# A change to a kernel

A Trainium2 kernel in raw Bass. Each change is traced through the code before it is run; then its result is given, and at the end why.

## The inputs

From the reference program:

~~~python
D_MODEL = 1024
BATCH = 1
SEQ = 512
DEPTH = 2
D_MIX = D_MODEL
CHUNK = 128
A_GROUPS = 4
A_WIDTH = D_MIX // 4
A_HEAD = A_WIDTH // A_GROUPS
B_GROUPS = 4
B_WIDTH = D_MIX // 4
CONV_W = 3
C_HEADS = 4
C_WIDTH = D_MIX // 2
C_HEAD = C_WIDTH // C_HEADS
ROPE_BASE = 10000.0
D_PROJ = 2 * A_WIDTH + 3 * B_WIDTH + 4 * C_WIDTH
D_FF = 2816
MACARON = 0.5
EPS = 1e-6
N_EVEN = (DEPTH + 1) // 2
N_ODD = DEPTH // 2
POOL_DIM = D_MODEL // 2
POOL_WINDOWS = (2, 4, 8, 16)
N_POOL_GROUPS = len(POOL_WINDOWS)
POOL_GROUP_DIM = POOL_DIM // N_POOL_GROUPS
MLA_HEADS = 8
QK_NOPE_DIM = 64
QK_ROPE_DIM = 32
QK_DIM = QK_NOPE_DIM + QK_ROPE_DIM
V_HEAD_DIM = 64
Q_LORA_RANK = 256
KV_LORA_RANK = 128
Q_BLOCK = 128
EVEN_IN_DIM = POOL_DIM + Q_LORA_RANK + KV_LORA_RANK + QK_ROPE_DIM
EVEN_MIX_DIM = POOL_DIM + MLA_HEADS * V_HEAD_DIM
LRU_WIDTH = D_MODEL
LRU_HEADS = 4
LRU_HEAD_DIM = LRU_WIDTH // LRU_HEADS
CONV_WIDTH = 4
LRU_C = 8.0
MEM_TOKENS = 256
MEM_HEADS = 4
RMS_EPS = 1e-6
def setup_inputs(seed=0):
    out = dict(first_inputs(seed))
    for name, value in second_inputs(seed + 1).items():
        if name != "x":
            out[name + "_2"] = value
    return out
def setup_inputs(seed=0):
    import zlib
    import numpy as np
    out = dict(_drawn_inputs(seed))
    spreads = {}
    factors = {'ev_norm_2': 4.138,
     'ev_pool_scale_2': 4.693,
     'ev_q_norm_2': 8.0,
     'ev_kv_norm_2': 8.0,
     'od_norm_2': 4.72,
     'od_b_rgate_2': 8.0,
     'od_b_igate_2': 8.0,
     'xa_norm_x_2': 8.0,
     'xa_norm_mem_2': 8.0,
     'ffn_norm_2': 3.138,
     'final_norm_2': 2.792}
    for name, (base, spread) in spreads.items():
        noise = np.random.default_rng([zlib.crc32(name.encode()), seed]).standard_normal(out[name].shape)
        drawn = base * np.exp(spread * noise) if base else spread * noise
        out[name] = __import__('jax').numpy.asarray(drawn.astype(out[name].dtype))
    for name, factor in factors.items():
        out[name] = (out[name] * factor).astype(out[name].dtype)
    return out
~~~

## The kernel

This version passes the check below. Parts that the changes do not touch are left out, as marked.

~~~python
from contextlib import ExitStack
import numpy as np
import concourse.bass as bass
from concourse import mybir
F32 = mybir.dt.float32
F32R = mybir.dt.float32r
I32 = mybir.dt.int32
ALU = mybir.AluOpType
ACT = mybir.ActivationFunctionType
AX = mybir.AxisListType
P = 128
SEQ = 512
D = 1024
KD = D // P
NB = SEQ // P
D_FF = 2816
KF = D_FF // P
DEPTH = 2
EPS = 1e-6
# ... lines 20 to 22 left out
MEM = 256
NEG = -1e30
# ... lines 25 to 27 left out
MLA_HEADS = 8
NOPE = 64
ROPE = 32
QK = NOPE + ROPE
XH = 4
# ... lines 33 to 36 left out
M2_STAGE = 6
# ... lines 38 to 40 left out
def column_plan():
    layer = {}
    at = 0
# ... lines 44 to 48 left out
    rest = {}
    at = 0
# ... lines 51 to 53 left out
        rest[name] = at
# ... lines 55 to 58 left out
def unit_order():
# ... lines 60 to 67 left out
    def memory(a):
        for h in range(XH):
            out.extend((kind, a, h, j) for kind in ("xq", "xk", "xv") for j in range(2))
        out.extend(("xo", a, m) for m in range(KD))
    for l in range(DEPTH):
        ffn(2 * l)
# ... lines 74 to 80 stand in the diff
    for i2 in range(2):
        out.extend(("m3x", 2 * i2 + e, j) for e in range(2) for j in range(2))
        for e in range(2):
            out.append(("m3w", 2 * i2 + e))
# ... lines 85 to 89 left out
U = unit_order()
NU = len(U)
SHARED = {
    "m1_vector": "ga ws rot_table centred centring z0 vinv vn hinv ret_n ret_g y1h y1 rot_c rot_s rot_in rope vT gg sm "
# ... lines 94 to 104 stand in the diff
    "xa_scalar": "mroot Vh exp3 pt3",
    "xa_tensor": "msum xvturn score3 turn3 pv3",
    "m3_vector": "lam series cut xp0 hc xp cv3_first cv3 xl la ix w_raw w m3ga drive scan gated y4h y4",
    "m3_scalar": "lam_exp xh sig tanh decayed a2 mult gelu3",
# ... lines 109 to 119 left out
    def tick(self, name, *event, by=1):
        of = SEMAPHORE.get(name, name)
        self.counts[of] = self.counts.get(of, 0) + by
        self.values[(name, *event)] = self.counts[of]
        return self.handle(of), by
    def at(self, name, *event):
        return self.handle(SEMAPHORE.get(name, name)), self.known[(name, *event)] if self.known else 1
class Memory:
    def __init__(self, nc, ctx):
        self.nc = nc
        self.stack = ctx
        sb = self.sb
        self.x = sb("x", KD * SEQ)
        self.gxh, self.gxl = sb("gxh", KD * SEQ, F32R), sb("gxl", KD * SEQ, F32R)
        self.raw = [sb(f"raw{r}", UNIT) for r in range(SLOTS)]
        self.whi = [sb(f"whi{r}", UNIT, F32R) for r in range(SLOTS)]
        self.wlo = [sb(f"wlo{r}", UNIT, F32R) for r in range(SLOTS)]
# ... lines 137 to 142 stand in the diff
        self.bank = [ctx.enter_context(nc.psum_tensor(f"bank{n}", [P, 512], F32)) for n in range(8)]
        self.f = [self.ffn_tiles(f) for f in range(6)]
        self.m1 = [self.mixer1_tiles(l) for l in range(DEPTH)]
        self.m2 = self.mixer2_tiles()
        self.xa = [self.memory_tiles(a) for a in range(2)]
        self.m3 = self.mixer3_tiles()
    def sb(self, name, cols, dt=F32):
        return self.stack.enter_context(self.nc.sbuf_tensor(name, [P, cols], dt))
# ... lines 151 to 173 left out
    def mixer2_tiles(self):
        outer = self.stack
        with ExitStack() as st:
            self.stack = st
            out = self.group("m2", [
# ... lines 179 to 191 stand in the diff
        return self.scoped(f"xa{a}", [
            ("yh", KD * SEQ, F32R), ("yl", KD * SEQ, F32R), ("mem", KD * MEM, F32), ("mh", KD * MEM, F32R),
            ("ml", KD * MEM, F32R), ("Rm", MEM, F32), ("Qh", 2 * SEQ, F32), ("Kh", 2 * MEM, F32), ("VT", 2 * MEM, F32),
# ... lines 195 to 205 left out
    def rc(self, name, j=0, n=1):
        return self.rcol[:, RCOL[name] + j:RCOL[name] + j + n]
    def lc(self, l, name, j=0, n=1):
        return self.lcols[l][:, LCOL[name] + j:LCOL[name] + j + n]
def seq(t, k, n=SEQ):
    return t[:, k * n:(k + 1) * n]
# ... lines 212 to 221 left out
    name, at = {6: ("xax", 0), 7: ("ffn", 0), 8: ("od", 0), 9: ("xax", 8), 10: ("ffn", 8), 11: ("final2", 0)}[i]
    return lambda m: M.rc(name, at + m)
LENS = [SEQ - P * i for i in range(NB)]
OFFS = [sum(LENS[:i]) for i in range(NB)]
ROW_AT = [P * i * (i + 1) // 2 for i in range(NB + 1)]
WIDE = [(i + 1) * P for i in range(NB)]
COL_AT = [ROW_AT[NB] - P * (NB - j) * (NB - j + 1) // 2 for j in range(NB)]
TURN_BANK = (4, 5, 7, 4)
def tensor_program(pe, S, M):
    bank = M.bank
    holds = {}
    ring = [0]
    def claim(b, *emptied):
        if b in holds:
            pe.wait_ge(*S.at(*holds[b]))
        holds[b] = emptied
        return bank[b]
    def next_bank(*emptied):
        ring[0] += 1
        return claim((ring[0] - 1) % 4, *emptied)
# ... lines 242 to 257 left out
    def product3(out, u, cols, h, l, first, last):
        hi, lo = M.whi[u % SLOTS], M.wlo[u % SLOTS]
        pe.matmul(out, hi[:, cols], h, start=first, stop=False)
        pe.matmul(out, hi[:, cols], l, start=False, stop=False)
        return pe.matmul(out, lo[:, cols], h, start=False, stop=last)
    def open_unit(key):
        u = U[key]
        pe.wait_ge(*S.at("hi", u))
        pe.wait_ge(*S.at("lo", u))
        return u
    def total(emptied, of, n=SEQ):
        b = claim(7, *emptied)
        return pe.matmul(b[:, 0:n], M.ones[:, :], of, start=True, stop=True)
# ... lines 271 to 290 left out
        i, T = F_STAGE[f], M.f[f]
# ... lines 292 to 298 left out
    def mixer1(l):
        i, T = M1_STAGE[l], M.m1[l]
# ... lines 301 to 319 left out
        for h in range(C_HEADS):
# ... lines 321 to 328 left out
            for n in range(NB):
                mm = pe.matmul(seq(b4, n, P), seq(T["vT"], n, P), T["centring"][:, :], start=True, stop=True)
# ... lines 331 to 334 left out
            for n, (b, o) in enumerate(((5, 0), (6, 0), (7, 0), (7, 256))):
                if n < 3:
                    claim(b, "sm", l, h, min(n, 2) if n < 2 else 3)
                mm = pe.matmul(bank[b][:, o:o + LENS[n]], seq(T["kr"], n, P), T["qr"][:, n * P:SEQ], start=True, stop=True)
# ... lines 339 to 341 left out
            for n in range(NB):
                pe.wait_ge(*S.at("sm", l, h, n))
                mm = pe.matmul(b4[:, n * P:SEQ], seq(T["vtok"], n, P), T["sm"][:, OFFS[n]:OFFS[n] + LENS[n]],
# ... lines 345 to 354 left out
        for j in range(2):
            b = claim(4 + j, "gbias", l, j)
            pe.wait_ge(*S.at("vtg", l, j))
            for k in range(2):
                for n in range(NB):
                    c = j * SEQ + n * P + k * 64
                    mm = pe.matmul(b[k * 64:k * 64 + 64, n * P:(n + 1) * P], T["vtg"][:, c:c + 64],
                                   seq(T["ws"], 2 * j + k, P), start=True, stop=True)
            mm.then_inc(*S.tick("gmix", l, j))
        for j in range(2):
            project(("m1", l, 20 + 3 * j), next_bank("cg", l, j)[:, :])
            project(("m1", l, 21 + 3 * j), next_bank("z", l, j)[:, :])
            project(("m1", l, 22 + 3 * j), next_bank("cy", l, j)[:, :])
        residual(i, [("o1", l, m) for m in range(KD)], [(seq(T["yh"], k), seq(T["yl"], k)) for k in Y_ORDER],
                 [("y1", l, k) for k in Y_ORDER])
# ... lines 370 to 388 stand in the diff
        for h in range(MLA_HEADS):
            b = next_bank("knope", h)
            product3(b[0:64, :], u, slice(h * 64, (h + 1) * 64), T["ch2"][:, :], T["cl2"][:, :], True, True).then_inc(
                *S.tick("kv_up", h))
        for n in range(NB):
            b = claim(4 + n % 2, "V", n)
            ts = slice(n * P, (n + 1) * P)
            wide = slice(4 * P, 8 * P)
            pe.matmul(b[:, :], T["ch2"][:, ts], M.whi[u % SLOTS][:, wide], start=True, stop=False)
# ... lines 398 to 409 stand in the diff
            u = open_unit(("qup", half))
            for e in range(4):
                b = next_bank(*(("rot_a", half), ("rot_b", half), ("qnope", half, 1), ("qnope", half, 3))[e])
                for k in range(2):
# ... lines 414 to 429 stand in the diff
            pe.wait_ge(*S.at("pn2", h, NB - 1))
            for j in range(NB):
                b = claim(TURN_BANK[j], "pt2", h, j)
                for i in range(j, NB):
                    tr = pe.transpose(seq(b, i - j, P), T[f"pr{n}"][:, ROW_AT[i] + j * P:ROW_AT[i] + (j + 1) * P],
                                      M.ident[:, :])
                tr.then_inc(*S.tick("turn2", h, j))
# ... lines 437 to 446 stand in the diff
        for h in range(MLA_HEADS):
            if h + 1 < MLA_HEADS:
                scores(h + 1)
# ... lines 450 to 455 left out
    def memory(a):
        i, T = XA_STAGE[a], M.xa[a]
# ... lines 458 to 480 left out
        def scores(h):
            for j in range(2):
                pe.wait_ge(*S.at("Qh", a, h, j))
                pe.wait_ge(*S.at("Kh", a, h, j))
            for n in range(NB):
                b = claim(4 + n // 2, "exp3", a, h, n + 1) if n % 2 == 0 else b
                for j in range(2):
                    mm = pe.matmul(seq(b, n % 2, MEM), T["Qh"][:, j * SEQ + n * P:j * SEQ + (n + 1) * P],
                                   seq(T["Kh"], j, MEM), start=j == 0, stop=j == 1)
                if n % 2:
                    mm.then_inc(*S.tick("score3", a, h, n // 2))
# ... lines 492 to 518 left out
    def mixer3():
        T = M.m3
        def gate_products(h):
# ... lines 522 to 524 left out
            for o in range(4):
                b = claim(4 + o, "sig", h, o)
                for k in range(2):
                    mm = product3(b[:, :], u, slice((2 * o + k) * P, (2 * o + k + 1) * P), seq(T[f"xh{n}"], k),
# ... lines 529 to 556 left out
def scalar_program(act, S, M, T_in):
    bank = M.bank
# ... lines 559 to 566 left out
    def ahead(key):
        split_hi(U[key] + AHEAD)
    def root(i):
        act.wait_ge(*S.at("sum", i))
        act.wait_ge(*(S.at("rstd", i - 1) if i else S.at("blocks")))
        act.activation(M.sd[:, :], bank[7][:, :], ACT.Sqrt, bias=EPS, scale=1.0 / D).then_inc(*S.tick("root", i))
    def residual(i, keys):
        per = len(keys) // KD
        for m in range(KD):
            for j in range(per):
                ahead(keys[m * per + j])
# ... lines 578 to 583 stand in the diff
            act.wait_ge(*S.at(f"x_tile{m}"))
            act.activation(seq(M.gxh, m), seq(M.x, m), ACT.Copy, scale=M.rc("first", m)).then_inc(
                *S.tick("gxh_act", m))
# ... lines 587 to 590 left out
        i, T = F_STAGE[f], M.f[f]
# ... lines 592 to 601 left out
    def mixer1(l):
        i, T = M1_STAGE[l], M.m1[l]
# ... lines 604 to 648 left out
        for j in range(2):
            act.wait_ge(*S.at("gturn", l, j))
            act.activation(seq(T["vtg"], j), bank[6 + j][:, :], ACT.Copy).then_inc(*S.tick("vtg", l, j))
        for n in range(20, 26):
            ahead(("m1", l, n))
        residual(i, [("o1", l, m) for m in range(KD)])
# ... lines 655 to 714 stand in the diff
            act.wait_ge(*S.at("latent", j))
        for half in range(2):
            ahead(("qup", half))
            for e in range(4):
                h, b, rows = half * 4 + e, bank[q_bank(half, 2 + e // 2)], slice(e % 2 * 64, e % 2 * 64 + 64)
                if e % 2 == 0:
                    act.wait_ge(*S.at("q_up", half, 2) if e == 0 else S.at("used", U[("qup", half)]))
                act.activation(T["Q"][0:64, h * SEQ:(h + 1) * SEQ], b[rows, :], ACT.Copy).then_inc(
                    *S.tick("qnope", half, e))
            act.wait_ge(*S.at("rot_q", half))
            for e in range(4):
# ... lines 726 to 731 stand in the diff
            act.wait_ge(*S.at("mx2", h))
            if h > 1:
                act.wait_ge(*S.at("turn2", h - 2, NB - 1))
            for i in range(NB):
                act.activation(T[f"pr{n}"][:, ROW_AT[i]:ROW_AT[i] + WIDE[i]], bank[i][:, 0:WIDE[i]], ACT.Exp,
                               bias=T[f"mx{n}"][:, i:i + 1], scale=scale, accum_out=T[f"sums{n}"][:, i:i + 1]).then_inc(
# ... lines 738 to 752 left out
    def memory(a):
        i, T = XA_STAGE[a], M.xa[a]
# ... lines 755 to 758 left out
        scale = (D // XH) ** -0.5
# ... lines 760 to 774 left out
        def exponentials(h):
# ... lines 776 to 778 left out
            for s in range(2):
                act.wait_ge(*S.at("mx3", a, h, s))
                for e in range(2):
                    m = 2 * s + e
                    act.activation(seq(T[f"pr{n}"], m, MEM), seq(bank[4 + s], e, MEM), ACT.Exp,
                                   bias=T[f"mx{n}"][:, m:m + 1], scale=scale,
# ... lines 785 to 800 left out
        T = M.m3
# ... lines 802 to 881 left out
class Ring:
    def __init__(self):
        self.n = 0
    def next(self):
        self.n += 1
        return (self.n - 1) % 4
    def many(self, n):
        return [self.next() for _ in range(n)]
def bank_plan():
    ring, out = Ring(), {}
# ... lines 892 to 908 left out
        residual(F_STAGE[2 * l + 1])
    out["c", 2], out["rk"], out["c", 0], out["c", 1] = ring.many(4)
    out["ub", 0], out["ub", 1], out["ub", 2] = 4, 5, 6
# ... lines 912 to 922 stand in the diff
            ffn(4)
            residual(F_STAGE[4])
            for h in (0, 2):
# ... lines 926 to 943 left out
def p_bank(j):
    return BANK["pool", j]
def q_bank(half, e):
    return BANK["q", half, e]
def vector_program(dve, S, M):
    bank = M.bank
    def at_bank(*key):
        return bank[BANK[key]]
    def rstd(i):
        dve.wait_ge(*S.at("root", i))
        dve.reciprocal(M.R[:, :], M.sd[:, :]).then_inc(*S.tick("rstd", i))
    def used(*key):
        return S.at("used", U[key])
    def residual(i, last, scale):
# ... lines 958 to 966 stand in the diff
                dve.wait_ge(*S.at("x", i - 1, m))
            else:
                dve.wait_ge(*S.at(f"x_tile{m}"))
            dve.scalar_tensor_tensor(M.xs[:, :], at_bank("xs", i, m)[:, :], scale, seq(M.x, m), ALU.mult,
                                     ALU.add).then_inc(*S.tick("xs", i, m))
            dve.wait_ge(*S.at("xs", i, m))
            dve.tensor_scalar(seq(M.gxh, m), M.xs[:, :], gain(m), None, ALU.mult).then_inc(*S.tick("gxh", i, m))
            dve.tensor_scalar(seq(M.x, m), M.xs[:, :], 1.0, None, ALU.mult).then_inc(*S.tick("x", i, m))
            dve.wait_ge(*S.at("gxh", i, m))
            dve.scalar_tensor_tensor(seq(M.gxl, m), M.xs[:, :], gain(m), seq(M.gxh, m).bitcast(F32), ALU.mult,
# ... lines 977 to 982 stand in the diff
            dve.wait_ge(*S.at("gxh_act", m))
            dve.scalar_tensor_tensor(seq(M.gxl, m), seq(M.x, m), M.rc("first", m), seq(M.gxh, m).bitcast(F32), ALU.mult,
                                     ALU.subtract).then_inc(*S.tick("gx", -1, m))
    def ffn(f):
        i, T = F_STAGE[f], M.f[f]
# ... lines 988 to 1008 left out
    def mixer1(l):
        i, T = M1_STAGE[l], M.m1[l]
        def split(src, tile):
            dve.tensor_scalar(seq(T["yh"], tile), src, 1.0, None, ALU.mult).then_inc(*S.tick("y1h", l, tile))
            dve.wait_ge(*S.at("y1h", l, tile))
            dve.tensor_tensor(seq(T["yl"], tile), src, seq(T["yh"], tile).bitcast(F32), ALU.subtract).then_inc(
                *S.tick("y1", l, tile))
# ... lines 1016 to 1101 left out
        for j in range(2):
            dve.wait_ge(*S.at("gmix", l, j))
            bias = seq(T["bs"], j, P)[:, None, :].to_broadcast([P, NB, P])
# ... lines 1105 to 1141 left out
    def mixer2():
        T = M.m2
        tmp, Rn = M.xs, M.sq
        angle, whole, rsin = T["rcos"][:, :], tmp[:, :], T["rsin"][:, :]
        TWO_PI = 2 * np.pi
# ... lines 1147 to 1154 stand in the diff
        dve.tensor_scalar(whole, angle, 1.0 / TWO_PI, 12582912.0, ALU.mult, ALU.add).then_inc(*S.tick("angle", 2))
        dve.wait_ge(*S.at("angle", 2))
        dve.tensor_scalar(whole, whole, -12582912.0, None, ALU.add).then_inc(*S.tick("angle", 3))
        for n, part in enumerate((p1, p2, p3)):
            dve.wait_ge(*S.at("angle", 3 + n))
            dve.scalar_tensor_tensor(angle, whole, -part, angle, ALU.mult, ALU.add).then_inc(*S.tick("angle", 4 + n))
        dve.wait_ge(*S.at("angle", 6))
        dve.tensor_scalar(rsin, angle, 3.141592, -3.141592, ALU.min, ALU.max).then_inc(*S.tick("angle", "rsin"))
        dve.tensor_scalar(angle, angle, float(np.pi / 2), None, ALU.add).then_inc(*S.tick("angle", 7))
        dve.wait_ge(*S.at("angle", 7))
        dve.tensor_scalar(whole, angle, float(np.pi), -TWO_PI, ALU.is_gt, ALU.mult).then_inc(*S.tick("angle", 8))
        dve.wait_ge(*S.at("angle", 8))
        dve.tensor_tensor(angle, angle, whole, ALU.add).then_inc(*S.tick("angle", 9))
        dve.wait_ge(*S.at("angle", 9))
        dve.tensor_scalar(angle, angle, 3.141592, -3.141592, ALU.min, ALU.max).then_inc(*S.tick("angle", "rcos"))
# ... lines 1170 to 1191 stand in the diff
        dve.wait_ge(*S.at("rk"))
        dve.wait_ge(*S.at("sin", "rcos"))
        dve.wait_ge(*S.at("rope_table"))
        dve.tensor_tensor(tmp[64:96, :], rk[96:P, :], T["rsin"][96:P, :], ALU.mult).then_inc(*S.tick("rk_s"))
        dve.wait_ge(*S.at("rk_s"))
        dve.tensor_tensor(rk[64:96, :], rk[64:96, :], T["rcos"][64:96, :], ALU.mult).then_inc(*S.tick("rk_c"))
        dve.wait_ge(*S.at("rk_c"))
        dve.tensor_tensor(rk[64:96, :], rk[64:96, :], tmp[64:96, :], ALU.add).then_inc(*S.tick("rk_turned"))
        for j in range(2):
            dve.wait_ge(*used("m2", 2 + j))
            dve.tensor_tensor(seq(T["Q"], 4 + j), at_bank("c", j)[:, :], Rn[:, :], ALU.mult).then_inc(*S.tick("c", j))
        for j in range(2):
            dve.wait_ge(*S.at("csq2", j))
        dve.tensor_tensor(T["ub1"][:, 0:SEQ], T["ub1"][:, 0:SEQ], T["ub2"][:, 0:SEQ], ALU.add).then_inc(*S.tick("cadd"))
        dve.wait_ge(*S.at("kr2"))
        dve.wait_ge(*S.at("kvroot"))
        dve.reciprocal(rk, M.sd[:, :]).then_inc(*S.tick("kv_rstd"))
        dve.wait_ge(*S.at("kv_rstd"))
        dve.scalar_tensor_tensor(seq(T["Q"], 6), seq(T["Q"], 6), M.rc("kvn"), rk, ALU.mult, ALU.mult).then_inc(
            *S.tick("cn", 2))
        dve.wait_ge(*S.at("cn", 2))
        dve.wait_ge(*S.at("qroot"))
        dve.reciprocal(rk, M.sd[:, :]).then_inc(*S.tick("q_rstd"))
        dve.wait_ge(*S.at("q_rstd"))
        for j in range(2):
            dve.scalar_tensor_tensor(seq(T["Q"], 4 + j), seq(T["Q"], 4 + j), M.rc("qn", j), rk, ALU.mult,
                                     ALU.mult).then_inc(*S.tick("cn", j))
        for j in (2, 0, 1):
            dve.wait_ge(*S.at("ch", j))
            dve.tensor_tensor(T[f"cl{j}"][:, :], seq(T["Q"], 4 + j), T[f"ch{j}"][:, :].bitcast(F32),
                              ALU.subtract).then_inc(*S.tick("latent", j))
        dve.wait_ge(*S.at("qsum"))
        for j in range(3):
            dve.memset(T[f"ub{j}"][:, 0:16], 0.0).then_inc(*S.tick("pads"))
        def pooled_lo(j):
            dve.wait_ge(*S.at("pooled_hi", j))
            dve.tensor_tensor(seq(T["yl"], j), seq(T["Q"], j), seq(T["yh"], j).bitcast(F32), ALU.subtract).then_inc(
                *S.tick("pooled", j))
        for j in range(4):
            dve.wait_ge(*used("m2", 4 + j))
            dve.wait_ge(*(S.at("pool_in", j - 1) if j else S.at("pads")))
            dve.tensor_tensor(T["ub0"][:, 16:], at_bank("ub", j)[:, :], Rn[:, :], ALU.mult).then_inc(*S.tick("ub", j))
# ... lines 1234 to 1242 left out
            pooled = seq(T["Q"], j)
            dve.scalar_tensor_tensor(pooled, src[:, 16:], 1.0 / n, T["ub0"][:, 16:], ALU.mult, ALU.subtract).then_inc(
                *S.tick("win", j, "mean"))
            dve.tensor_tensor(tmp[:, 0:16], src[:, 16:32], seq(T["inv"], j, 16), ALU.mult).then_inc(
                *S.tick("win", j, "head"))
            dve.wait_ge(*S.at("win", j, "head"))
            dve.tensor_tensor(pooled[:, 0:16], tmp[:, 0:16], T["ub0"][:, 16:32], ALU.subtract).then_inc(
                *S.tick("pool_in", j))
# ... lines 1251 to 1261 stand in the diff
            if half:
                dve.wait_ge(*S.at("qr", 3))
            dve.tensor_tensor(rot, bank[q_bank(half, 0)][:, :], T["rcos"][:, :], ALU.mult).then_inc(
                *S.tick("rot_a", half))
            dve.wait_ge(*S.at("q_up", half, 1))
            dve.tensor_tensor(tmp[:, :], bank[q_bank(half, 1)][:, :], T["rsin"][:, :], ALU.mult).then_inc(
# ... lines 1268 to 1296 stand in the diff
                dve.reduce_max(T[f"mx{n}"][:, i:i + 1], bank[i][:, 0:WIDE[i]], AX.X).then_inc(*S.tick("mx2_raw", h, i))
            dve.wait_ge(*S.at("mx2_raw", h, NB - 1))
            dve.tensor_scalar(T[f"mx{n}"][:, :], T[f"mx{n}"][:, :], -scale, None, ALU.mult).then_inc(*S.tick("mx2", h))
# ... lines 1300 to 1306 left out
                dve.tensor_scalar(rows, rows, T[f"sums{n}"][:, i:i + 1], None, ALU.mult).then_inc(*S.tick("pn2", h, i))
# ... lines 1308 to 1314 left out
        def keep_pair(pair):
            tile = 4 + pair
            dve.wait_ge(*S.at("yf", 2 * pair + 1))
            dve.tensor_scalar(seq(T["yh"], tile), yf[:, :], 1.0, None, ALU.mult).then_inc(*S.tick("y2h", tile))
# ... lines 1319 to 1330 stand in the diff
            if h:
                keep_values(h - 1)
            if h and h % 2 == 0:
# ... lines 1334 to 1337 left out
            dve.scalar_tensor_tensor(seq(M.x, j), seq(M.x, j), M.rc("final1", j), M.R[:, :], ALU.mult,
                                     ALU.mult).then_inc(*S.tick("x_scaled", j))
        residual(M2_STAGE, lambda m: ("o2", m), 1.0)
    def memory(a):
        i, T = XA_STAGE[a], M.xa[a]
        scale = (D // XH) ** -0.5
# ... lines 1344 to 1349 left out
        sq = T["pr0"]
        dve.wait_ge(*S.at("msq", a, 1))
        dve.tensor_tensor(sq[:, :], sq[:, :], T["pr1"][:, :], ALU.add).then_inc(*S.tick("msq", a, 2))
# ... lines 1353 to 1413 left out
                dve.tensor_scalar(seq(T["yh"], tile), T["yt"][:, :], 1.0, None, ALU.mult).then_inc(*S.tick("y3h", a, tile))
                dve.wait_ge(*S.at("y3h", a, tile))
                dve.tensor_tensor(seq(T["yl"], tile), T["yt"][:, :], seq(T["yh"], tile).bitcast(F32),
                                  ALU.subtract).then_inc(*S.tick("y3", a, tile))
# ... lines 1418 to 1426 left out
        T = M.m3
        rstd(M3_STAGE)
        lam, e, w, hc, sp8, cut = M.rc("lam", 0, 8), T["lt"][:, 0:8], T["lt"][:, 8:16], T["hc"], T["sp8"], T["cut"]
# ... lines 1430 to 1458 left out
        dve.tensor_copy(cut[:, :], T["pos"][:, :]).then_inc(*S.tick("cut", 0))
        dve.wait_ge(*S.at("cut", 0))
        dve.tensor_scalar(cut[:, :], cut[:, :], 0.0, 256.0, ALU.is_equal, ALU.mult).then_inc(*S.tick("cut", 1))
# ... lines 1462 to 1527 left out
                dve.tensor_scalar(seq(T["yh"], h * 2 + j), seq(T["t"], j), 1.0, None, ALU.mult).then_inc(
                    *S.tick("y4h", h * 2 + j))
            for j in range(2):
                dve.wait_ge(*S.at("y4h", h * 2 + j))
                dve.tensor_tensor(seq(T["yl"], h * 2 + j), seq(T["t"], j), seq(T["yh"], h * 2 + j).bitcast(F32),
                                  ALU.subtract).then_inc(*S.tick("y4", h * 2 + j))
# ... lines 1534 to 1559 left out
        dve.tensor_tensor(M.lc(l, "next", 0, 8), M.lc(l, "next", 0, 8), M.lc(l, "next_too", 0, 8), ALU.mult).then_inc(
            *S.tick("gains"))
# ... lines 1562 to 1578 left out
def pool_program(pool, S, M):
    for name, t in (("ones", M.ones), ("blocks", M.blocks), ("causal", M.causal)):
        pool.memset(t[:, :], 1.0).then_inc(*S.tick("fill", name))
    pool.memset(M.ident[:, :], 0.0).then_inc(*S.tick("fill", "ident"))
# ... lines 1583 to 1588 stand in the diff
        r = u % SLOTS
        pool.wait_ge(*S.at("hi", u))
        pool.tensor_tensor(M.wlo[r][:, :], M.raw[r][:, :], M.whi[r][:, :].bitcast(F32), ALU.subtract).then_inc(
# ... lines 1592 to 1603 left out
        S, M = Signals(nc, ctx, known), Memory(nc, ctx)
# ... lines 1605 to 1610 left out
def m_tiles(w):
    k, m = w.shape
    return w.reshape(k // P, P, m // P, P).transpose(2, 1, 0, 3).reshape(m // P, P, k)
# ... lines 1614 to 1617 left out
def stream(i):
# ... lines 1619 to 1638 left out
    pw = np.concatenate([i["ev_pool_w_2"][0].transpose(1, 0, 2).reshape(P, 512), zero[0][:, 0:512]], 1)
    q = i["ev_w_q_up_2"][0].reshape(2, P, MLA_HEADS, QK)
    plain, rotary, swapped = q[..., 0:64], q[..., 64:96], np.concatenate([q[..., 80:96], q[..., 64:80]], -1)
    q_units = []
    for h in (0, 4):
        t = [a.reshape(2, P, P) for a in (rotary[:, :, h:h + 4], swapped[:, :, h:h + 4],
# ... lines 1645 to 1651 stand in the diff
        per = [[q[2 * h:2 * h + 2], kv[2 * h:2 * h + 2], kv[8 + 2 * h:10 + 2 * h]] for h in range(XH)]
        return [t for p in per for t in p] + [m_tiles(i["xa_w_o_2"][l])]
    def ffn(l):
# ... lines 1655 to 1668 left out
def tables():
    half = P // 2
    pos = np.arange(SEQ, dtype=np.float32)
    inv = (10000.0 ** (-np.arange(half) / half)).astype(np.float32)
    ang = (inv[:, None] * pos[None, :]).astype(np.float64)
    cos = np.concatenate([np.cos(ang)] * 2).astype(np.float32)
    sin = np.concatenate([np.sin(ang), -np.sin(ang)]).astype(np.float32)
# ... lines 1676 to 1685 left out
def kernel(**inputs):
# ... lines 1687 to 1689 left out
    cos, sin, decay, invcnt, consts = tables()
# ... lines 1691 to 1708 left out
    def program(known):
        nc = bacc.Bacc("TRN2", target_bir_lowering=False, num_devices=1)
        T_in = {k: nc.dram_tensor(k, a.shape, mybir.dt.from_np(a.dtype), kind="ExternalInput").ap()
                for k, a in arrays.items()}
        T_in["outT"] = nc.dram_tensor("outT", (D, SEQ), F32, kind="ExternalOutput").ap()
# ... lines 1714 to 1718 left out
~~~

## The check

Each version is built for the chip and then run in the instruction-level simulator with its race detector on. The run must end, and the outputs must be finite and agree with the reference within bounds. A version can fail by a data race, a semaphore race, a deadlock, NaN or inf, wrong values, a read of memory that it has not written, or a refusal by the build. The simulator fills memory that was never written with NaN and refuses most reads of bytes that still belong to an earlier tile.

## Change 1, to the kernel above

~~~diff
--- before.py
+++ after.py
@@ -74,7 +74,7 @@
         mixer1(l)
         ffn(2 * l + 1)
     out.extend(("m2", n) for n in range(8))
-    out.extend([("kvup",), ("poolw",), ("qup", 0), ("qup", 1)])
+    out.extend([("kvup",), ("qup", 0), ("qup", 1), ("poolw",)])
     out.extend(("o2", m) for m in range(KD))
     memory(0)
     ffn(4)
@@ -94,11 +94,11 @@
                  "sg ret gbias gm cg cg2 z cv cvR cy",
     "m1_scalar": "gelu csq vroot hroot vtok silu1 rsq vtg",
     "m1_tensor": "mean var hvar vturn score1 inner gturn gmix",
-    "m2_vector": "angle rope_table total Rn c rk rk_s rk_c rk_turned cadd kv_rstd cn q_rstd latent pads pooled ub win "
-                 "pool_in pool_lo rot_a rot_b rot_q off x_scaled",
-    "m2_scalar": "sin fsq Rn_root csq2 kr2 kvroot qroot ch pooled_hi knope V pool_hi qnope qr",
-    "m2_tensor": "fsum kvsum qsum kv_up q_up turned_mask",
-    "attend_vector": "Qs Vs mask2 mx2_raw mx2 recip2 pn2 yf y2h y2",
+    "m2_vector": "acc2 angle rope_table Rn c rk rk_s rk_c rk_turned cadd kv_rstd cn q_rstd latent pads pooled ub win "
+                 "pool_in pool_lo rot_a rot_b rot_q x_scaled",
+    "m2_scalar": "sq2 sin Rn_root csq2 kr2 kvroot qroot ch pooled_hi knope V pool_hi qnope qr",
+    "m2_tensor": "fsum kvsum qsum kv_up q_up",
+    "attend_vector": "mask2 mx2_raw mx2 recip2 pn2 yf y2h y2",
     "attend_scalar": "exp2 pt2",
     "attend_tensor": "score2 turn2 pv2",
     "xa_vector": "msq macc mgxh mgx Qh m_rstd Kh VT mx3_raw mx3 recip3 pn3 yt y3h y3",
@@ -137,6 +137,7 @@
         self.R, self.acc = sb("R", SEQ), sb("acc", SEQ)
         self.sq, self.xs, self.sd = sb("sq", SEQ), sb("xs", SEQ), sb("sd", SEQ)
         self.ones, self.ident = sb("ones", P), sb("ident", P)
+        self.epsilons, self.later = sb("epsilons", P), sb("later", P)
         self.lcols = [sb(f"lcol{l}", LCOL["all"]) for l in range(DEPTH)]
         self.rcol = sb("rcol", RCOL["all"])
         self.blocks, self.causal = sb("blocks", P), sb("causal", P)
@@ -179,13 +180,11 @@
                 ("yh", KD * SEQ, F32R), ("yl", KD * SEQ, F32R), ("Q", MLA_HEADS * SEQ, F32), ("K", MLA_HEADS * SEQ, F32),
                 ("V", NB * SEQ, F32)])
             out |= self.scoped("m2", [
-                ("rcos", SEQ, F32), ("rsin", SEQ, F32), ("ch0", SEQ, F32R), ("ch1", SEQ, F32R), ("ch2", SEQ, F32R),
-                ("cl0", SEQ, F32R), ("cl1", SEQ, F32R), ("cl2", SEQ, F32R), ("pos", SEQ, I32), ("ub0", SEQ + 16, F32),
-                ("ub1", SEQ + 16, F32), ("ub2", SEQ + 16, F32), ("inv", 4 * 16, F32)])
+                ("ub1", SEQ + 16, F32), ("ub2", SEQ + 16, F32), ("inv", 4 * 16, F32), ("ch2", SEQ, F32R), ("cl2", SEQ, F32R), ("ub0", SEQ + 16, F32), ("rcos", SEQ, F32), ("rsin", SEQ, F32),
+                ("ch0", SEQ, F32R), ("ch1", SEQ, F32R), ("cl0", SEQ, F32R), ("cl1", SEQ, F32R)])
             out |= self.scoped("m2", [
-                ("Qs0", SEQ, F32), ("Qs1", SEQ, F32), ("Vs0", NB * NOPE, F32), ("Vs1", NB * NOPE, F32),
-                ("pr0", 10 * P, F32), ("pr1", 10 * P, F32), ("pt0", 10 * P, F32), ("pt1", 10 * P, F32), ("mx0", NB, F32),
-                ("mx1", NB, F32), ("sums0", NB, F32), ("sums1", NB, F32), ("off", P, F32)])
+                ("pr0", 10 * P, F32), ("mx0", NB, F32), ("mx1", NB, F32), ("sums0", NB, F32), ("sums1", NB, F32),
+                ("pr1", 10 * P, F32), ("pt0", 10 * P, F32), ("pt1", 10 * P, F32)])
         self.stack = outer
         return out
     def memory_tiles(self, a):
@@ -370,19 +369,22 @@
     def mixer2():
         T = M.m2
         project(("m2", 0), next_bank("c", 2)[:, :], M2_STAGE)
+        pe.wait_ge(*S.at("acc", M2_STAGE - 1, KD - 1))
+        pe.wait_ge(*S.at("acc2", KD - 1))
+        b = claim(6, "Rn_root")
+        pe.matmul(b[:, :], M.ones[:, :], M.R[:, :], start=True, stop=False)
+        pe.matmul(b[:, :], M.epsilons[:, :], M.acc[:, :], start=False, stop=True).then_inc(*S.tick("fsum"))
         norm(M2_STAGE)
         project(("m2", 1), next_bank("rk")[:, :])
         project(("m2", 2), next_bank("c", 0)[:, :])
+        pe.wait_ge(*S.at("csq2", 2))
+        total(("kvroot",), T["ub0"][:, 0:SEQ]).then_inc(*S.tick("kvsum"))
         project(("m2", 3), next_bank("c", 1)[:, :])
         project(("m2", 4), claim(4, "ub", 0)[:, :])
-        pe.wait_ge(*S.at("total", 2))
-        total(("Rn", 0), seq(T["K"], 0)).then_inc(*S.tick("fsum"))
+        pe.wait_ge(*S.at("cadd"))
+        total(("qroot",), T["ub1"][:, 0:SEQ]).then_inc(*S.tick("qsum"))
         project(("m2", 5), claim(5, "ub", 1)[:, :])
         project(("m2", 6), claim(6, "ub", 2)[:, :])
-        pe.wait_ge(*S.at("csq2", 2))
-        total(("kvroot",), T["ub0"][:, 0:SEQ]).then_inc(*S.tick("kvsum"))
-        pe.wait_ge(*S.at("cadd"))
-        total(("qroot",), T["ub1"][:, 0:SEQ]).then_inc(*S.tick("qsum"))
         project(("m2", 7), next_bank("ub", 3)[:, :])
         u = open_unit(("kvup",))
         pe.wait_ge(*S.at("latent", 2))
@@ -398,12 +400,6 @@
             pe.matmul(b[:, :], T["ch2"][:, ts], M.wlo[u % SLOTS][:, wide], start=False, stop=False)
             mm = pe.matmul(b[:, :], T["cl2"][:, ts], M.whi[u % SLOTS][:, wide], start=False, stop=True)
             mm.then_inc(*S.tick("kv_up", MLA_HEADS + n) if n < NB - 1 else S.tick("used", u))
-        u = open_unit(("poolw",))
-        for j in range(4):
-            b = next_bank("pool_lo", j)
-            pe.wait_ge(*S.at("pooled", j))
-            mm = product3(b[:, :], u, slice(j * P, (j + 1) * P), seq(T["yh"], j), seq(T["yl"], j), True, True)
-        mm.then_inc(*S.tick("used", u))
         for j in (0, 1):
             pe.wait_ge(*S.at("latent", j))
         for half in range(2):
@@ -414,16 +410,17 @@
                     mm = product3(b[:, :], u, slice((2 * e + k) * P, (2 * e + k + 1) * P), T[f"ch{k}"][:, :],
                                   T[f"cl{k}"][:, :], k == 0, k == 1)
                 mm.then_inc(*S.tick("q_up", half, e) if e < 3 else S.tick("used", u))
-        b = claim(7, "off")
-        pe.transpose(b[:, 0:P], M.causal[:, :], M.ident[:, :]).then_inc(*S.tick("turned_mask"))
-        for h in range(MLA_HEADS):
+        u = open_unit(("poolw",))
+        for j in range(4):
+            b = next_bank("pool_lo", j)
+            pe.wait_ge(*S.at("pooled", j))
+            mm = product3(b[:, :], u, slice(j * P, (j + 1) * P), seq(T["yh"], j), seq(T["yl"], j), True, True)
+        mm.then_inc(*S.tick("used", u))
+        def scores(h):
             pe.wait_ge(*S.at("qr", h))
-        def scores(h):
-            n = h % 2
-            pe.wait_ge(*S.at("Qs", h))
             for i in range(NB):
                 b = claim(i, "exp2", h, i)
-                pe.matmul(b[:, 0:WIDE[i]], T[f"Qs{n}"][0:QK, i * P:WIDE[i]],
+                pe.matmul(b[:, 0:WIDE[i]], T["Q"][0:QK, h * SEQ + i * P:h * SEQ + WIDE[i]],
                           T["K"][0:QK, h * SEQ:h * SEQ + WIDE[i]], start=True, stop=True).then_inc(*S.tick("score2", h, i))
         def turn(h):
             n = h % 2
@@ -437,10 +434,9 @@
         def values(h):
             n = h % 2
             b = claim(6, "yf", h)
-            pe.wait_ge(*S.at("Vs", h))
             for j in range(NB):
                 pe.wait_ge(*S.at("pt2", h, j))
-                mm = pe.matmul(b[0:64, j * P:SEQ], seq(T[f"Vs{n}"], j, NOPE),
+                mm = pe.matmul(b[0:64, j * P:SEQ], T["V"][:, j * SEQ + h * NOPE:j * SEQ + (h + 1) * NOPE],
                                T[f"pt{n}"][:, COL_AT[j]:COL_AT[j] + SEQ - j * P], start=j == 0, stop=j == NB - 1)
             mm.then_inc(*S.tick("pv2", h))
         scores(0)
@@ -578,6 +574,9 @@
             act.wait_ge(*S.at("xs", i, m))
             act.wait_ge(*S.at("acc", i, m - 1))
             act.activation(M.sq[:, :], M.xs[:, :], ACT.Square).then_inc(*S.tick("sq", i, m))
+            if i == M2_STAGE - 1:
+                act.wait_ge(*S.at("acc2", m - 1))
+                act.activation(M.sd[:, :], M.xs[:, :], ACT.Square, scale=M.rc("final1", m)).then_inc(*S.tick("sq2", m))
     def fresh():
         act.wait_ge(*S.at("rcol"))
         for m in range(KD):
@@ -655,60 +654,61 @@
     def mixer2():
         T = M.m2
         act.wait_ge(*S.at("gx", M2_STAGE - 1, KD - 1))
-        act.dma_start(T["pos"][:, :], T_in["pos"]).then_inc(*S.tick("pos2", by=16))
+        act.dma_start(seq(T["Q"], 0).bitcast(I32), T_in["pos"]).then_inc(*S.tick("pos2", by=16))
         act.dma_start(T["inv"][:, :], T_in["invcnt"]).then_inc(*S.tick("pos2", by=16))
+        ahead(("m2", 0))
+        act.wait_ge(*S.at("fsum"))
+        act.wait_ge(*S.at("acc", M2_STAGE - 1, KD - 1))
+        act.activation(M.sq[:, :], bank[6][:, :], ACT.Sqrt, bias=EPS * EPS, scale=1.0 / D).then_inc(*S.tick("Rn_root"))
+        root(M2_STAGE)
+        ahead(("m2", 1))
+        act.wait_ge(*S.at("c", 2))
+        act.activation(T["ub0"][:, 0:SEQ], seq(T["Q"], 6), ACT.Square).then_inc(*S.tick("csq2", 2))
+        ahead(("m2", 2))
         for name in ("rsin", "rcos"):
             act.wait_ge(*S.at("angle", name))
             act.activation(T[name][:, :], T[name][:, :], ACT.Sin).then_inc(*S.tick("sin", name))
-        ahead(("m2", 0))
-        root(M2_STAGE)
-        ahead(("m2", 1))
-        ahead(("m2", 2))
-        for j in range(KD):
-            act.activation(seq(T["K"], j), seq(M.x, j), ACT.Square, scale=M.rc("final1", j)).then_inc(*S.tick("fsq", j))
+        act.wait_ge(*S.at("kvsum"))
+        act.wait_ge(*S.at("rstd", M2_STAGE))
+        act.activation(M.sd[:, :], bank[7][:, :], ACT.Sqrt, bias=EPS, scale=1.0 / P).then_inc(*S.tick("kvroot"))
         ahead(("m2", 3))
-        ahead(("m2", 4))
-        act.wait_ge(*S.at("Rn", 1))
-        act.activation(M.sq[:, :], M.sq[:, :], ACT.Sqrt, bias=EPS, scale=1.0 / D).then_inc(*S.tick("Rn_root"))
-        ahead(("m2", 5))
-        ahead(("m2", 6))
-        act.wait_ge(*S.at("c", 2))
-        act.activation(T["ub0"][:, 0:SEQ], seq(T["Q"], 6), ACT.Square).then_inc(*S.tick("csq2", 2))
         act.wait_ge(*S.at("rk_turned"))
-        act.wait_ge(*S.at("total", 2))
-        act.wait_ge(*S.at("fsum"))
         act.activation(T["K"][64:96, :].rearrange("p (h t) -> p h t", h=MLA_HEADS),
                        seq(T["Q"], 7)[64:96, :][:, None, :].to_broadcast([32, MLA_HEADS, SEQ]), ACT.Copy).then_inc(
             *S.tick("kr2"))
+        act.wait_ge(*S.at("cn", 2))
+        act.activation(T["ch2"][:, :], seq(T["Q"], 6), ACT.Copy).then_inc(*S.tick("ch", 2))
         for j in range(2):
             act.wait_ge(*S.at("c", j))
             act.activation(T[f"ub{1 + j}"][:, 0:SEQ], seq(T["Q"], 4 + j), ACT.Square).then_inc(*S.tick("csq2", j))
-        act.wait_ge(*S.at("kvsum"))
-        act.wait_ge(*S.at("rstd", M2_STAGE))
-        act.activation(M.sd[:, :], bank[7][:, :], ACT.Sqrt, bias=EPS, scale=1.0 / P).then_inc(*S.tick("kvroot"))
+        ahead(("m2", 4))
         act.wait_ge(*S.at("qsum"))
         act.wait_ge(*S.at("kv_rstd"))
         act.activation(M.sd[:, :], bank[7][:, :], ACT.Sqrt, bias=EPS, scale=0.5 / P).then_inc(*S.tick("qroot"))
-        for j in (2, 0, 1):
+        ahead(("m2", 5))
+        for j in range(2):
             act.wait_ge(*S.at("cn", j))
             act.activation(T[f"ch{j}"][:, :], seq(T["Q"], 4 + j), ACT.Copy).then_inc(*S.tick("ch", j))
-        ahead(("m2", 7))
-        for j in range(4):
+        ahead(("m2", 6))
+        def pooled_hi(j):
             act.wait_ge(*S.at("pool_in", j))
             act.activation(seq(T["yh"], j), seq(T["Q"], j), ACT.Copy).then_inc(*S.tick("pooled_hi", j))
+        pooled_hi(0)
+        pooled_hi(1)
+        ahead(("m2", 7))
+        pooled_hi(2)
         ahead(("kvup",))
         for h in range(MLA_HEADS):
+            if h < 4:
+                act.wait_ge(*S.at("pool_in", h))
             act.wait_ge(*S.at("kv_up", h))
             act.activation(T["K"][0:64, h * SEQ:(h + 1) * SEQ], bank[h_bank(h)][0:64, :], ACT.Copy).then_inc(
                 *S.tick("knope", h))
+            if h == 3:
+                pooled_hi(3)
         for n in range(NB):
             act.wait_ge(*S.at("kv_up", MLA_HEADS + n) if n < NB - 1 else S.at("used", U[("kvup",)]))
             act.activation(seq(T["V"], n), bank[4 + n % 2][:, :], ACT.Copy).then_inc(*S.tick("V", n))
-        ahead(("poolw",))
-        act.wait_ge(*S.at("used", U[("poolw",)]))
-        for j in range(4):
-            act.activation(seq(T["yh"], j), bank[p_bank(j)][:, :], ACT.Copy, scale=M.rc("pool", j)).then_inc(
-                *S.tick("pool_hi", j))
         for j in range(4):
             act.wait_ge(*S.at("pooled", j))
         for j in range(3):
@@ -726,6 +726,11 @@
                 h = half * 4 + e
                 act.activation(T["Q"][64:96, h * SEQ:(h + 1) * SEQ], T["ub0"][32 * e:32 * e + 32, 0:SEQ],
                                ACT.Copy).then_inc(*S.tick("qr", h))
+        ahead(("poolw",))
+        act.wait_ge(*S.at("used", U[("poolw",)]))
+        for j in range(4):
+            act.activation(seq(T["yh"], j), bank[p_bank(j)][:, :], ACT.Copy, scale=M.rc("pool", j)).then_inc(
+                *S.tick("pool_hi", j))
         scale = QK ** -0.5
         def exponentials(h):
             n = h % 2
@@ -912,11 +917,11 @@
     out["ub", 3] = ring.next()
     for h in range(MLA_HEADS):
         out["knope", h] = ring.next()
-    for j in range(4):
-        out["pool", j] = ring.next()
     for half in range(2):
         for e in range(4):
             out["q", half, e] = ring.next()
+    for j in range(4):
+        out["pool", j] = ring.next()
     residual(M2_STAGE)
     for a in range(2):
         if a:
@@ -958,9 +963,14 @@
         gain = gain_after(M, i)
         dve.wait_ge(*S.at("sum", i))
         dve.memset(M.acc[:, :], 0.0).then_inc(*S.tick("acc", i, -1))
+        if i == M2_STAGE - 1:
+            dve.wait_ge(*S.at("hidden", 3, KF - 1))
+            dve.memset(M.R[:, :], 0.0).then_inc(*S.tick("acc2", -1))
         for m in range(KD):
             dve.wait_ge(*used(*last(m)))
             dve.wait_ge(*S.at("acc", i, m - 1))
+            if i == M2_STAGE - 1:
+                dve.wait_ge(*S.at("acc2", m - 1))
             if i == M2_STAGE:
                 dve.wait_ge(*S.at("x_scaled", m))
             elif i:
@@ -977,6 +987,10 @@
                                      ALU.subtract).then_inc(*S.tick("gx", i, m))
             dve.wait_ge(*S.at("sq", i, m))
             dve.tensor_tensor(M.acc[:, :], M.acc[:, :], M.sq[:, :], ALU.add).then_inc(*S.tick("acc", i, m))
+            if i == M2_STAGE - 1:
+                dve.wait_ge(*S.at("acc2", m - 1))
+                dve.wait_ge(*S.at("sq2", m))
+                dve.tensor_tensor(M.R[:, :], M.R[:, :], M.sd[:, :], ALU.add).then_inc(*S.tick("acc2", m))
     def fresh():
         dve.wait_ge(*S.at("rcol"))
         for m in range(KD):
@@ -1147,8 +1161,13 @@
         p1 = float(np.float32(6.28125))
         p2 = float(np.float32(0.0019340515))
         p3 = TWO_PI - p1 - p2
+        dve.wait_ge(*S.at("Rn_root"))
+        dve.reciprocal(Rn[:, :], Rn[:, :]).then_inc(*S.tick("Rn"))
+        dve.wait_ge(*used("m2", 0))
+        dve.wait_ge(*S.at("Rn"))
+        dve.tensor_tensor(seq(T["Q"], 6), at_bank("c", 2)[:, :], Rn[:, :], ALU.mult).then_inc(*S.tick("c", 2))
         dve.wait_ge(*S.at("pos2"))
-        dve.tensor_copy(angle, T["pos"][:, :]).then_inc(*S.tick("angle", 0))
+        dve.tensor_copy(angle, seq(T["Q"], 0).bitcast(I32)).then_inc(*S.tick("angle", 0))
         dve.wait_ge(*S.at("angle", 0))
         dve.tensor_scalar(angle, angle, M.rc("freq"), None, ALU.mult).then_inc(*S.tick("angle", 1))
         dve.wait_ge(*S.at("angle", 1))
@@ -1170,22 +1189,6 @@
         dve.wait_ge(*S.at("sin", "rsin"))
         dve.tensor_scalar(rsin, rsin, M.rc("sign"), None, ALU.mult).then_inc(*S.tick("rope_table"))
         rstd(M2_STAGE)
-        for n, tiles in enumerate((4, 2, 1)):
-            dve.wait_ge(*S.at("fsq", KD - 1) if n == 0 else S.at("total", n - 1))
-            dve.tensor_tensor(T["K"][:, 0:tiles * SEQ], T["K"][:, 0:tiles * SEQ],
-                              T["K"][:, tiles * SEQ:2 * tiles * SEQ], ALU.add).then_inc(*S.tick("total", n))
-        dve.wait_ge(*S.at("fsum"))
-        dve.wait_ge(*S.at("rstd", M2_STAGE))
-        dve.tensor_tensor(Rn[:, :], bank[7][:, :], M.R[:, :], ALU.mult).then_inc(*S.tick("Rn", 0))
-        dve.wait_ge(*S.at("Rn", 0))
-        dve.tensor_tensor(Rn[:, :], Rn[:, :], M.R[:, :], ALU.mult).then_inc(*S.tick("Rn", 1))
-        dve.wait_ge(*S.at("Rn_root"))
-        dve.reciprocal(Rn[:, :], Rn[:, :]).then_inc(*S.tick("Rn", 2))
-        dve.wait_ge(*S.at("Rn", 2))
-        dve.tensor_tensor(Rn[:, :], Rn[:, :], M.R[:, :], ALU.mult).then_inc(*S.tick("Rn", 3))
-        dve.wait_ge(*used("m2", 0))
-        dve.wait_ge(*S.at("Rn", 3))
-        dve.tensor_tensor(seq(T["Q"], 6), at_bank("c", 2)[:, :], Rn[:, :], ALU.mult).then_inc(*S.tick("c", 2))
         rk = seq(T["Q"], 7)
         dve.wait_ge(*used("m2", 1))
         dve.tensor_tensor(rk, bank[BANK["rk"]][:, :], Rn[:, :], ALU.mult).then_inc(*S.tick("rk"))
@@ -1251,11 +1254,6 @@
             if j:
                 pooled_lo(j - 1)
         pooled_lo(3)
-        for j in range(4):
-            dve.wait_ge(*S.at("pool_hi", j))
-            dve.scalar_tensor_tensor(seq(T["yl"], j), bank[p_bank(j)][:, :], M.rc("pool", j),
-                                     seq(T["yh"], j).bitcast(F32), ALU.mult, ALU.subtract).then_inc(
-                *S.tick("pool_lo", j))
         rot = T["ub0"][:, 0:SEQ]
         for half in range(2):
             dve.wait_ge(*S.at("q_up", half, 0))
@@ -1268,29 +1266,12 @@
                 *S.tick("rot_b", half))
             dve.wait_ge(*S.at("rot_b", half))
             dve.tensor_tensor(rot, rot, tmp[:, :], ALU.add).then_inc(*S.tick("rot_q", half))
-        dve.wait_ge(*S.at("qr", MLA_HEADS - 1))
-        dve.wait_ge(*S.at("used", U[("qup", 1)]))
         yf, scale = tmp, QK ** -0.5
-        V3 = T["V"][:, :].rearrange("p (b c) -> p b c", b=NB)
-        dve.wait_ge(*S.at("turned_mask"))
-        dve.tensor_scalar(T["off"][:, :], bank[7][:, 0:P], -1.0, -NEG, ALU.add, ALU.mult).then_inc(*S.tick("off"))
-        def queries(h):
-            if h > 1:
-                dve.wait_ge(*S.at("score2", h - 2, NB - 1))
-            dve.tensor_scalar(T[f"Qs{h % 2}"][0:QK, :], T["Q"][0:QK, h * SEQ:(h + 1) * SEQ], 1.0, None,
-                              ALU.mult).then_inc(*S.tick("Qs", h))
-        def head_values(h):
-            if h > 1:
-                dve.wait_ge(*S.at("pv2", h - 2))
-            dve.tensor_scalar(T[f"Vs{h % 2}"][:, :].rearrange("p (b c) -> p b c", b=NB),
-                              V3[:, :, h * NOPE:(h + 1) * NOPE], 1.0, None, ALU.mult).then_inc(*S.tick("Vs", h))
         def maxima(h):
             n = h % 2
             for i in range(NB):
                 dve.wait_ge(*S.at("score2", h, i))
-                if i == 0 and h == 0:
-                    dve.wait_ge(*S.at("off"))
-                dve.tensor_tensor(bank[i][:, i * P:WIDE[i]], bank[i][:, i * P:WIDE[i]], T["off"][:, :],
+                dve.tensor_tensor(bank[i][:, i * P:WIDE[i]], bank[i][:, i * P:WIDE[i]], M.later[:, :],
                                   ALU.add).then_inc(*S.tick("mask2", h, i))
             for i in range(NB):
                 dve.wait_ge(*S.at("mask2", h, i))
@@ -1319,12 +1300,13 @@
             dve.wait_ge(*S.at("y2h", tile))
             dve.tensor_tensor(seq(T["yl"], tile), yf[:, :], seq(T["yh"], tile).bitcast(F32), ALU.subtract).then_inc(
                 *S.tick("y2", tile))
-        queries(0)
+        for j in range(4):
+            dve.wait_ge(*S.at("pool_hi", j))
+            dve.scalar_tensor_tensor(seq(T["yl"], j), bank[p_bank(j)][:, :], M.rc("pool", j),
+                                     seq(T["yh"], j).bitcast(F32), ALU.mult, ALU.subtract).then_inc(
+                *S.tick("pool_lo", j))
         maxima(0)
         for h in range(MLA_HEADS):
-            if h + 1 < MLA_HEADS:
-                queries(h + 1)
-            head_values(h)
             normalise(h)
             if h + 1 < MLA_HEADS:
                 maxima(h + 1)
@@ -1583,6 +1565,11 @@
     pool.wait_ge(*S.at("fill", "ident"))
     pool.affine_select(out=M.ident[:, :], in_=M.ident[:, :], compare_op=ALU.not_equal, fill=1.0, base=0,
                        pattern=[[-1, P]], channel_multiplier=1).then_inc(*S.tick("masks", "ident"))
+    pool.memset(M.epsilons[:, :], EPS).then_inc(*S.tick("fill", "epsilons"))
+    pool.memset(M.later[:, :], 0.0).then_inc(*S.tick("fill", "later"))
+    pool.wait_ge(*S.at("fill", "later"))
+    pool.affine_select(out=M.later[:, :], in_=M.later[:, :], compare_op=ALU.is_ge, fill=NEG, base=0,
+                       pattern=[[-1, P]], channel_multiplier=1).then_inc(*S.tick("masks", "later"))
     pool.affine_select(out=M.causal[:, :], in_=M.causal[:, :], compare_op=ALU.is_ge, fill=0.0, base=0,
                        pattern=[[1, P]], channel_multiplier=-1).then_inc(*S.tick("masks", "causal"))
     for u in range(NU):
@@ -1645,7 +1632,7 @@
                                           plain[:, :, h:h + 2], plain[:, :, h + 2:h + 4])]
         q_units.append(np.stack(t).transpose(2, 0, 1, 3).reshape(1, P, UNIT))
     kv = i["ev_w_kv_up_2"][0].reshape(P, MLA_HEADS, 2, 64).transpose(0, 2, 1, 3).reshape(1, P, UNIT)
-    out += [kv, pw[None]] + q_units + [m_tiles(i["ev_w_out_2"][0])]
+    out += [kv] + q_units + [pw[None]] + [m_tiles(i["ev_w_out_2"][0])]
     def xa(l):
         q = m_tiles(i["xa_w_q_2"][l])
         kv = m_tiles(i["xa_w_kv_2"][l])
~~~

### Trace

1. Hunks in order.
- Unit order and `stream`: `poolw` moves behind both `qup` units, on both sides.
- `SHARED`: `acc2` joins `m2_vector` and `sq2` joins `m2_scalar`. `total`, `off`, `fsq`, `turned_mask`, `Qs` and `Vs` go.
- `Memory`: new `epsilons` and `later`, 128 columns each. The m2 scratch tiles are reordered; `pos`, `Qs*`, `Vs*` and `off` are dropped.
- Tensor: `fsum` becomes two matmuls into bank 6. `kvsum` moves after unit m2 2, `qsum` after m2 4, `poolw` after `qup`. Scores read `T["Q"]` and values read `T["V"]` directly.
- Scalar: `sq2` into `M.sd` during residual stage 5, and a new order in `mixer2`.
- Bank plan: pool banks come after the q banks.
- Vector: `acc2` sums in `M.R`, a new `Rn`, `pool_lo` moved, `maxima` uses `M.later`.
- Pool: fills of `epsilons` and `later`.

2. Is the new `Rn` the same number? The old one is R / sqrt(F·R²/D + EPS), with 1/R² = acc/D + EPS. That equals 1 / sqrt((F + EPS·acc)/D + EPS²). The matmuls give F from `M.ones` on `M.R` and EPS·acc from `M.epsilons` on `M.acc`; `scale=1.0 / D` and `bias=EPS * EPS` finish it. The algebra agrees. How the build supplies such a float bias is not visible.

3. Stage 5 buffers. The memset of `M.R` ticks `acc2(-1)`, and Scalar's first `sq2` into `M.sd` waits for it. That tick is behind the Vector read of `M.sd` in `rstd(5)`. At m=3 Scalar waits `acc2(2)`, which follows the Vector read of `sq2(2)`. Could Vector overwrite `M.xs` for m=4 while `sq2(3)` reads it? Vector waits `sq2(3)` before `acc2(3)`, and trip 4 waits `acc2(3)`. At m=7, Tensor waits `acc2(KD - 1)` before `fsum`, and Scalar waits `fsum` before `root(6)` rewrites `M.sd`. Closed.

4. `M.R` is read by `fsum` and rewritten by `rstd(6)`. The latter waits `root(6)`, which Scalar issues after its wait on `fsum`. `M.acc` is cleared only after `sum(6)`, which follows `fsum` on Tensor. Bank 6 is held by `Rn_root`, and `claim(6,"ub",2)` waits for it.

5. `later`: the value is p − i, kept at 0 where it is ≥ 0, else NEG. The old `off` was (causal transposed − 1)·1e30, with ones where p ≥ i. They match. Pool fills both new tiles before its first `lo` tick, and every Tensor unit waits `lo`, so the fills come before the readers.

6. Now the crossing order of Scalar and Vector in `mixer2`. Scalar as changed: `Rn_root`, `root(6)`, `ahead(m2,1)`, wait `c 2`, `csq2 2`, `ahead(m2,2)`, wait angle and Sin twice, wait `kvsum`, wait `rstd`, `kvroot`, `ahead(m2,3)`, wait `rk_turned`, `kr2`, wait `cn 2`, `ch 2`. Only after that comes the loop holding `S.tick("csq2", j)` for j = 0, 1.

7. Vector as changed. The hunk at 1189 ends with the `rk` multiply and the next starts at 1254. The offset is +19 before the first of them; 16 lines are removed there, leaving +3, which is exactly 1254 − 1251. Nothing between them is altered. So Vector still runs: `rk`, `rk_s`, `rk_c`, `rk_turned`, `c 0`, `c 1`, then
`for j in range(2): dve.wait_ge(*S.at("csq2", j))`,
then `cadd`, wait `kr2`, wait `kvroot`, `kv_rstd`, and only then the `scalar_tensor_tensor` ticking `("cn", 2)`.

8. Does that close a circle? Scalar stands at `act.wait_ge(*S.at("cn", 2))` and has issued no `csq2 0`. Vector stands at the wait on `csq2 0` and has issued no `cn 2`. In the old order Scalar did `csq2 0` and `csq2 1` right after `kr2`, and waited on `cn` only after `qroot`, so the circle was not there.

9. Could shared counters let one wait through early? `tick` counts per shared semaphore and `at` returns the recorded value of that event.
- On `m2_scalar`: eight `sq2`, `Rn_root`, `csq2 2`, two `sin`, `kvroot` and `kr2` give 14. `ch 2` is 15, and `csq2 0` is 16. Scalar stops at 14, while Vector needs 16.
- On `m2_vector`: `cn 2` comes after `c 1`, `cadd` and `kv_rstd`. Vector stops at `c 1`, so two ticks (`cadd`, `kv_rstd`) and `cn 2` itself are missing.

Each engine takes its waits in stream order, so neither can skip ahead. No third engine ticks these names: `csq2` is ticked only in Scalar code and `cn` only in Vector code.

10. Is the circle reached? Scalar's `kvsum` needs Tensor through unit m2 2 and `csq2 2`. The latter is ticked before `ahead(m2,2)`, and its input `c 2` needs only `Rn` and unit m2 0. Vector's `angle` steps follow `c 2`; `sin` follows them; `rk_turned` needs unit m2 1. All of these can proceed, so both engines arrive at their blocked waits. Should Vector stop sooner, at `used(m2, 3)`, Scalar is still blocked and the run still does not end. Tensor then stops at the `cadd` wait before `qsum`.

11. Remaining places, briefly.
- Scratch overlay: `pr0` takes columns 0 to 1280 over `ub1`, `ub2`, `inv` and part of `ch2`. `exp2 0` waits `mx2 0`, behind the Vector pool windows and the Tensor `kvup` matmuls. `pr1` covers part of `ub0`, whose last reads are the `qr` copies; Vector waits for the `pool_hi` ticks, which stand behind them on Scalar, before the `mx2 1` tick that Scalar awaits before writing `pr1`.
- `poolw` banks follow the q banks in both Tensor order and `bank_plan`. `scores` claims banks 0 to 3 and so waits `pool_lo`.
- `pos` now lands in `seq(T["Q"], 0)`, read at `angle 0` after `pos2`; Vector's pooled write there comes later.
- Scratch columns shrink more than the 256 new ones add, so space is no concern.

12. Weighing: the algebra, the mask, the stage 5 hand-offs and the overlays hold on the printed lines. The one fault found is certain on every schedule: Scalar waits for `cn 2` before producing `csq2 0`, and Vector waits for `csq2 0` before producing `cn 2`. The small alternative is a build refusal over the new bias constant, about which the printed lines say nothing. The forecast is a hang in `mixer2`.

Verdict before the run: it deadlocks (chance of passing: 3 in 100).

### Result

The version deadlocked.

~~~text
DeadlockException: Deadlock detected!
simulate(): machine quiescent with 20 timeline(s) still parked — deadlock:
  core 0 I-11991: parked on SemWait { wait: SyncWait { sync_type: semaphore, id: 128, ant_name: Some("m2_vector"), wait_mode: sem_ge_imm, wait_value: Some(31), wait_reg: None }, receive_overhead_ns: 12 }
  core 0 I-1934: parked on SemWait { wait: SyncWait { sync_type: semaphore, id: 112, ant_name: Some("hi"), wait_mode: sem_ge_imm, wait_value: Some(347), wait_reg: None }, receive_overhead_ns: 35 }
  core 0 I-20945: parked on SemWait { wait: SyncWait { sync_type: semaphore, id: 128, ant_name: Some("m2_vector"), wait_mode: sem_ge_imm, wait_value: Some(33), wait_reg: None }, receive_overhead_ns: 8 }
[cut]
~~~

## Trying a fix

Steps 6 to 10 found this circle. With `acc2` giving nine ticks, `c 1` is `m2_vector` 30: the wait for 33 is Scalar's for `cn 2`, and 31 is Tensor's for `cadd`. `hi` 347 is Pool's downstream wait; Vector's line is cut. Scalar must square both latents first.

~~~diff
--- before.py
+++ after.py
@@ -677,9 +677,9 @@
                        seq(T["Q"], 7)[64:96, :][:, None, :].to_broadcast([32, MLA_HEADS, SEQ]), ACT.Copy).then_inc(
             *S.tick("kr2"))
-        act.wait_ge(*S.at("cn", 2))
-        act.activation(T["ch2"][:, :], seq(T["Q"], 6), ACT.Copy).then_inc(*S.tick("ch", 2))
         for j in range(2):
             act.wait_ge(*S.at("c", j))
             act.activation(T[f"ub{1 + j}"][:, 0:SEQ], seq(T["Q"], 4 + j), ACT.Square).then_inc(*S.tick("csq2", j))
+        act.wait_ge(*S.at("cn", 2))
+        act.activation(T["ch2"][:, :], seq(T["Q"], 6), ACT.Copy).then_inc(*S.tick("ch", 2))
         ahead(("m2", 4))
         act.wait_ge(*S.at("qsum"))
~~~

Scalar's `csq2` now needs only `c`, which Vector ticks before it waits for `csq2`. Vector then passes `cadd`, `kr2` and `kvroot` to `cn 2`, which frees `ch 2`, and `cadd` frees Tensor's `qsum`. The counts are taken from the new order, and no tile is moved. The remaining risk is a later fault in the rearranged pool, query or scratch steps that the hang hid, or an unprinted wait inside `ahead`. Both look unlikely. Chance of passing: 87 in 100.

The patched version passed the check.

The run confirms that the new order ends and agrees with the reference; the version was not run on a chip. The patch cures the circle and keeps the change apart from the place of the `ch 2` step in Scalar's hunk; no hunk was tested alone. It gives up issuing `ch 2` before the `csq2` squares. "Scalar must square both latents first" is too strong: Vector's steps could move instead. "Pool's downstream wait" is likely only, as loader lines are left out.

## Why change 1 failed

The deciding rule comes from the code: each engine passes its waits in stream order, so a tick placed behind a wait cannot help to satisfy it. Before the change Scalar issued both `csq2` ticks ahead of any wait on `cn`, which protected the same Vector lines. A chip would hang too, since the debugging page of the Trainium skill names unsatisfiable semaphore waits as a cause of hangs.

The trace in hindsight. The forecast was right. Step 8 decided it, after step 7 used the hunk offsets to show that the Vector lines between the hunks were unaltered. Step 9's counts hold.

The patched version's pass settles that the build did not refuse the bias of `EPS * EPS`, the doubt in steps 2 and 12. It also bears out in the simulator the hand-offs and overlays of steps 3, 4 and 11, which the hang had partly hidden. Step 3 on `rstd(5)` rests partly on left-out ffn lines. Step 5 takes the fills as complete from Pool's order of issue. For `epsilons` there is more: Pool's wait for the `fill` tick of `later` also counts the earlier `fill` tick of `epsilons`. No printed line waits by name for the `affine_select` that finishes `later`; what covers it is the `lo` wait of step 5, counted on a later Pool instruction, and no result shown here is from a chip.

To carry over. When an engine's waits and increments are reordered, list its stream and those of the engines it exchanges ticks with, in order. A tick may stand behind a wait on another engine, as long as following the waits from engine to engine never leads back to a tick that stands behind the first wait.
